# A change to a kernel

A Trainium2 kernel in raw Bass. Each change is traced through the code before it is run; then its result is given, and at the end why.

## The inputs

From the reference program:

~~~python
D_MODEL = 1024
BATCH = 1
SEQ = 512
DEPTH = 1
N_META = 16
BLOCK_Q = 128
RMS_EPS = 1e-6
MLA_HEADS = 16
MLA_Q_RANK = 256
MLA_KV_RANK = 128
MLA_NOPE_DIM = 64
MLA_ROPE_DIM = 32
MLA_V_DIM = 64
MLA_WIDTH = MLA_HEADS * MLA_V_DIM
MLA_SCALE = 1.0 / math.sqrt(MLA_NOPE_DIM + MLA_ROPE_DIM)
ROPE_THETA = 10000.0
FOX_HEADS = 16
FOX_HEAD_DIM = 64
FOX_WIDTH = FOX_HEADS * FOX_HEAD_DIM
FOX_SCALE = 1.0 / math.sqrt(FOX_HEAD_DIM)
IN_SPLITS = (MLA_Q_RANK, MLA_KV_RANK, MLA_ROPE_DIM, MLA_WIDTH,
             FOX_WIDTH, FOX_WIDTH, FOX_WIDTH, FOX_HEADS, FOX_WIDTH,
             D_MODEL, D_MODEL)
IN_WIDTH = sum(IN_SPLITS)
DEPTH_2 = 2
EPS = 1e-6
CONV_WIDTH = 3
A_HEADS = 8
A_HEAD_DIM = 64
A_WIDTH = A_HEADS * A_HEAD_DIM
POOL_WINDOWS = (2, 4, 8, 16)
B_GROUPS = len(POOL_WINDOWS)
B_GROUP_DIM = 128
B_WIDTH = B_GROUPS * B_GROUP_DIM
EVEN_IN = 3 * A_WIDTH + B_WIDTH
EVEN_MIX = A_WIDTH + B_WIDTH
CHUNK = 128
C_HEADS = 8
C_HEAD_DIM = 128
C_WIDTH = C_HEADS * C_HEAD_DIM
def setup_inputs(seed=0):
    out = dict(first_inputs(seed))
    for name, value in second_inputs(seed + 1).items():
        if name != "x":
            out[name + "_2"] = value
    return out
def setup_inputs(seed=0):
    import zlib
    import numpy as np
    out = dict(_drawn_inputs(seed))
    spreads = {}
    factors = {'sgu_norm_2': 4.754, 'b_spatial_2': 3.314, 'b_conv_ffn_2': 6.063}
    for name, (base, spread) in spreads.items():
        noise = np.random.default_rng([zlib.crc32(name.encode()), seed]).standard_normal(out[name].shape)
        drawn = base * np.exp(spread * noise) if base else spread * noise
        out[name] = __import__('jax').numpy.asarray(drawn.astype(out[name].dtype))
    for name, factor in factors.items():
        out[name] = (out[name] * factor).astype(out[name].dtype)
    return out
~~~

## The kernel

This version passes the check below. Parts that the changes do not touch are left out, as marked.

~~~python
from contextlib import ExitStack
import math
import numpy as np
import concourse.bass as bass
from concourse import mybir
F32 = mybir.dt.float32
F32R = mybir.dt.float32r
BF16 = mybir.dt.bfloat16
ACT = mybir.ActivationFunctionType
ALU = mybir.AluOpType
AX = mybir.AxisListType
P = 128
D = 1024
KT = D // P
SEQ = 512
# ... lines 16 to 19 left out
EPS = 1e-6
# ... lines 21 to 26 left out
MLA_SCALE = 1.0 / math.sqrt(NOPE + ROPE)
# ... lines 28 to 39 left out
W_GA = W_ZF + D
W_GB = W_GA + D
# ... lines 42 to 48 stand in the diff
    "pro_act": ("f1", "f2", "f3", "sq1", "kpe", "sq2", "forget", "sd1", "rb1", "hi1", "hi2", "sq3", "sd2",
        "rb2", "hi3"),
# ... lines 51 to 54 left out
SEVEN = ("p1", "p4", "p3", "p2", "p6", "p5", "p7")
OF_LAST = (1, 2)
ORDER = ([(PLAIN, p) for p in (0, 3, 4, 5, 6)] + [(f, p) for f in range(PLAIN + 1, FT) for p in range(7)]
         + [(FT, p) for p in OF_LAST])
NTH = {at: n for n, at in enumerate(ORDER)}
N_PROD = len(ORDER)
N_PAIR = FT - PLAIN
# ... lines 62 to 68 stand in the diff
VEC_ROWS = (("pre_g", 8), ("q_g", 2), ("kv_g", 1), ("post_g", 8), ("mix_g", 16), ("ffn_g", 16),
            ("pool_scale", 4), ("sgu_g", 8), ("conv_a", 12), ("final_g", 8))
# ... lines 71 to 109 left out
def hybrid_blocks_kernel(nc, a, rope_t, consts, out):
    forget_dram = nc.dram_tensor("forget_rows", [HEADS, 2, LEN], F32, kind="Internal").ap()
    with ExitStack() as ctx:
# ... lines 113 to 115 left out
        def sem(name):
            if name not in sems:
                sems[name] = ctx.enter_context(nc.semaphore(name))
            return sems[name]
        ps = ctx.enter_context(nc.psum_tensor("ps", [P, 8 * 512], F32))
        def bank(b, lo=0, hi=512, rows=slice(0, P)):
            return ps[rows, b * 512 + lo:b * 512 + hi]
# ... lines 123 to 125 left out
        wsp = sb("w_split", [P, 2, 2, UNIT], F32R)
# ... lines 127 to 198 left out
        gpad, at = view(tmp, rest, 2, 516)
        cnv, at = view(tmp, at, 2, SEQ)
        hid, at = view(tmp, at, 1, SEQ)
        rbc_ffn, at = view(tmp, at, 1, SEQ)
# ... lines 203 to 228 left out
        def ffn_vec(layer, row, f):
            c = N_VEC + layer * FFN_ROWS + row * FT + f
            return vec[:, c:c + 1] if isinstance(f, int) else vec[:, bass.ds(c, 1)]
        def idx(i):
            return i if isinstance(i, int) else bass.ds(i, 1)
        def loop(eng, n, body):
            body(0, True, n == 1)
            if n > 3:
                with eng.Fori(1, n - 1) as i:
# ... lines 238 to 244 left out
        def w_load(sp, c, parts, i=0, k=0):
            if c >= 2 or k:
                sp.wait_ge(sem("w_lo"), num(c, i, k) - 1)
# ... lines 248 to 270 left out
        def w_hi(act, c, i=0, k=0, kind=None):
            if c >= len(KINDS):
                return
            kind = kind or KINDS[c]
            half = k // 2
            act.wait_ge(sem(f"w_load{c % 2}"), 32 * (c // 2 + 1) + (i * (32 * half) if k else 0))
            if c >= 2:
                act.wait_ge(sem("w_used"), num(c, i, k) - 1)
            pieces = split_pairs(kind, raw[:, c % 2, :], wsp[:, c % 2, HI, :])
            for n, (src, dst) in enumerate(pieces):
                ins = act.copy(dst, src)
            ins.then_inc(sem("w_hi"), 1)
        def w_lo(eng, c, i=0, k=0, kind=None, cuts=1):
            if c >= len(KINDS):
                return
            kind = kind or KINDS[c]
            eng.wait_ge(sem("w_hi"), num(c, i, k) + 1)
            src = split_pairs(kind, raw[:, c % 2, :], wsp[:, c % 2, HI, :])
            dst = split_pairs(kind, raw[:, c % 2, :], wsp[:, c % 2, LO, :])
            n = UNIT // cuts
            for (r, hi), (_, lo) in zip(src, dst):
                if kind == "full" and cuts > 1:
                    for at_ in range(0, UNIT, n):
                        ins = eng.tensor_tensor(lo[:, at_:at_ + n], r[:, at_:at_ + n], hi[:, at_:at_ + n], ALU.subtract)
                else:
                    ins = eng.tensor_tensor(lo, r, hi, ALU.subtract)
            ins.then_inc(sem("w_lo"), 1)
        CUTS = 4
        def w_ready(pe, c, i=0, k=0):
            pe.wait_ge(sem("w_lo"), num(c, i, k) + 1)
# ... lines 301 to 311 left out
        def product_low_last(pe, out_ap, c, moving, ks, start, ready, stop=False):
# ... lines 313 to 321 left out
        def product(pe, out_ap, c, moving, ks=range(KT), start=True, stop=True, n0=0, ready=None):
            last = None
            total = [(k, ws, ms) for k in ks for ws, ms in PASSES]
            for n, (k, ws, ms) in enumerate(total):
                if ready and n % len(PASSES) == 0:
                    ready(k)
                last = pe.matmul(out_ap, w_tile(c, ws, k - n0), moving(k, ms),
                                 start=start and n == 0, stop=stop and n == len(total) - 1,
                                 skip_group_check=True)
            return last
# ... lines 332 to 394 left out
        def act_prologue(act):
# ... lines 396 to 430 left out
            act.activation(fe, fe, ACT.Exp, scale=-1.0).then_inc(sem("pro_act"), 1)
            act.wait_ge(sem("pro_act"), PRO_STEP["pro_act"].index("f2") + 1)
            act.activation(fe, fe, ACT.Ln, bias=1.0).then_inc(sem("pro_act"), 1)
# ... lines 434 to 441 left out
            act.wait_ge(sem("w_used"), PRO + 3)
# ... lines 443 to 447 left out
            act.activation(cqd, bank(6, 0, NQ), ACT.Sqrt, scale=1.0 / (Q_RANK * MLA_SCALE ** 2),
                           bias=EPS / MLA_SCALE ** 2).then_inc(sem("pro_act"), 1)
# ... lines 450 to 454 left out
            act.wait_ge(sem("w_used"), PRO + 4)
# ... lines 456 to 460 left out
            act.activation(sd, bank(7, 0, 5), ACT.Sqrt, scale=1.0 / KV_RANK, bias=EPS).then_inc(sem("pro_act"), 1)
# ... lines 462 to 514 left out
            dve.wait_ge(sem("w_used"), PRO + 1)
# ... lines 516 to 583 left out
        def pe_prologue(pe):
# ... lines 585 to 617 left out
            pe.wait_ge(sem("w_hi"), PRO + 1)
# ... lines 619 to 625 left out
            halves(PRO, (0, 1), (6, 7), 96, (2,)).then_inc(sem("w_used"), 1)
            w_ready(pe, PRO + 1)
            product(pe, bank(2), PRO + 1, u_real).then_inc(sem("w_used"), 1)
            vectors()
            w_ready(pe, PRO + 2)
            product(pe, bank(3), PRO + 2, u_real).then_inc(sem("w_used"), 1)
# ... lines 632 to 640 left out
            halves(PRO + 3, (4, 5), range(3, KT)).then_inc(sem("w_used"), 1)
# ... lines 642 to 765 left out
                ins.then_inc(sem("w_used"), 1)
        def mla_units(s, c):
            return (c + 1, c, c + 2) if isinstance(s, int) and s == 0 else (c, c + 1, c + 2)
        def products_mla(pe, s, c, kk=0, i=0):
# ... lines 770 to 797 left out
                mla_q(pe, 0, qkv, 0).then_inc(sem("w_used" if later else "qn_done"), 1)
# ... lines 799 to 806 left out
            def z(b, c, ks):
                if ks[0] == 0 and later and b == 2:
                    pe.wait_ge(sem("w_hi"), num(c, i, kk) + 1)
# ... lines 810 to 820 left out
                    ins.then_inc(sem("w_used"), 1)
# ... lines 822 to 873 left out
                    ins.then_inc(sem("w_used"), 1)
# ... lines 875 to 888 left out
                    ins.then_inc(sem("w_used"), 1)
# ... lines 890 to 945 left out
        def act_z(act, tile, b, c, kk=0, i=0):
            act.wait_ge(sem("w_used"), num(c, i, kk) + 1)
            z = bank(b) if isinstance(tile, int) else bank(b).rearrange("p (a n) -> p a n", a=1)
            act.activation(big[:, idx(tile), :], z, ACT.Copy, scale=0.5).then_inc(sem("z_read"), 1)
# ... lines 950 to 986 left out
        def old_scores_done(eng, s):
            if not (isinstance(s, int) and s < 2):
                eng.wait_ge(sem("scores"), 8 * s - 8)
# ... lines 990 to 992 left out
                    act.wait_ge(sem("w_used"), num(c, i, kk) + 1)
            else:
                act.wait_ge(sem("w_used"), num(c, i, kk) + 1)
# ... lines 996 to 1012 left out
                    act.wait_ge(sem("w_used"), num(c + 1, i, kk) + 1)
# ... lines 1014 to 1019 left out
            act.wait_ge(sem("w_used"), num(c + 2, i, kk) + 1)
# ... lines 1021 to 1032 left out
                    act.wait_ge(sem("w_used"), num(mla_units(s, c)[0], i, kk) + 1)
# ... lines 1034 to 1211 left out
        def gate(eng, pr):
            eng.wait_ge(sem("z_silu"), pr + 1)
            eng.wait_ge(sem("o_summed"), 2 * pr + 2)
            z = big[:, idx(pr), :]
            o = o_sum[:, 0, :] if isinstance(pr, int) else o_sum
            eng.tensor_tensor(z, o, z, ALU.mult).then_inc(sem("gated"), 1)
# ... lines 1218 to 1227 left out
        def rope_low(eng, s, par, hh):
            eng.wait_ge(sem("rope_hi"), s + 1)
            rows = pe_rows(hh)
            q = q_t[2 * par + hh][rows]
            eng.tensor_tensor(q[:, LO, :], rot[rows, 0, :], q[:, HI, :], ALU.subtract).then_inc(sem("rope_lo"), 1)
# ... lines 1233 to 1321 left out
        def pool_rows(pool, g, par):
            pool.wait_ge(sem("scores"), 8 * (g + PAIRS - 1))
            if isinstance(g, int):
                pool.wait_ge(sem("pm_copied"), 8 * (g + PAIRS - 1))
                pool.wait_ge(sem("w_lo"), C8 + 3 * g + 1)
# ... lines 1327 to 1355 left out
        def pool_step(pool, s, attn, gemm, par, c, kk=0, i=0, nxt=None):
            pr = s - 1
            if isinstance(s, int) and s == 0:
                w_lo(pool, c + 2)
                pool.wait_ge(sem("w_lo"), c + 3)
# ... lines 1361 to 1444 left out
        def pe_mix(pe):
            def body(n, first, last):
                for j in range(2 if first else 0, 4):
# ... lines 1448 to 1451 left out
                    if j < 2:
                        moving = u_real
                    else:
                        moving = lambda k, part, j=j: o_r[:, 8 * (j - 2) + k, part, :]
                    ready = (lambda k: pe.wait_ge(sem("o_lo"), 8 * (j - 2) + k + 1)) if first else None
                    product(pe, bank(j), c, moving, ready=ready).then_inc(sem("w_used"), 1)
# ... lines 1458 to 1467 left out
                    act.wait_ge(sem("w_used"), MIX + j + 1 + 4 * n)
# ... lines 1469 to 1477 left out
                act.wait_ge(sem("w_used"), MIX + 3 + 4 * n)
                w_hi(act, MIX + 4, n, 4, "full")
                act.wait_ge(sem("w_used"), MIX + 4 + 4 * n)
# ... lines 1481 to 1490 left out
        def dve_mix(dve):
# ... lines 1492 to 1496 left out
            dve.wait_ge(sem("w_lo"), MIX + 4)
# ... lines 1498 to 1505 left out
                    dve.wait_ge(sem("w_used"), MIX + j + 3 + 4 * n)
# ... lines 1507 to 1545 left out
            units(1, range(0, 8), 0).then_inc(sem("w_used"), 1)
            pe_final_early(pe)
            units(0, range(8, 16), 1)
            units(0, range(16, FT), 2).then_inc(sem("w_used"), 1)
# ... lines 1550 to 1554 left out
            units(1, range(19, FT), 2).then_inc(sem("w_used"), 1)
            pe_final_half(pe, 1)
        def pe_residual(pe, name, moving, ready, tag, banks_read, order=range(KT)):
# ... lines 1558 to 1560 left out
            def woven():
# ... lines 1562 to 1567 left out
                        ins.then_inc(sem("w_used"), 1)
                    elif k >= KT - 4:
                        product(pe, bank(1), c0 + 1, moving, (k - KT + 4,), start=k == KT - 4, stop=False)
                product(pe, bank(1), c0 + 1, moving, range(3, KT), start=False).then_inc(sem("w_used"), 1)
            def body(i, first, last):
# ... lines 1573 to 1575 left out
                for j in range(2):
# ... lines 1577 to 1584 left out
                            .then_inc(sem("w_used"), 1)
                    else:
                        k0 = 0
                        for m, ks in enumerate(DOWN):
                            c = c0 + 3 * j + m
                            w_ready(pe, c, i, 6)
                            product(pe, bank(j), c, moving, range(k0, k0 + ks), start=m == 0, stop=m == 2, n0=k0,
                                    ready=ready if first and j == 0 else None) \
                                .then_inc(sem("w_used"), 1)
                            k0 += ks
            loop(pe, KT // 2, body)
        def load_residual(sp, name, dram, after_first=None):
# ... lines 1597 to 1616 left out
        def act_residual(act, name, gain, tag):
            c0, per = FIRST[name], res_units(name)
            def body(i, first, last):
                for j in range(2):
                    if tag == "down1" and last and j == 1:
                        act.wait_ge(sem("w_used"), LAST + 1)
# ... lines 1623 to 1627 left out
                        act.wait_ge(sem("w_used"), num(c, i, 2 * per) + 1)
# ... lines 1629 to 1636 left out
                    if gain:
                        hn = h[:, idx(n), :]
                        dst = next_u(tag, n, HI)
                        act.activation(dst, hn, ACT.Copy, scale=vcol(*gain_at(gain, n))).then_inc(sem("hs_hi"), 1)
# ... lines 1641 to 1659 left out
                    dve.wait_ge(sem("w_used"), num(c0 + per * j + per - 1, i, 2 * per) + 1)
# ... lines 1661 to 1709 left out
        def act_stats(act, tag, bc=True, tok=False):
            act.wait_ge(sem("summed"), norms_done(tag))
            if tok:
                act.activation(sstok, bank(6, 0, NQ), ACT.Sqrt, scale=1.0 / D, bias=EPS).then_inc(sem("rms_tok"), 1)
            if bc:
                act.activation(norm_row(tag), bank(7), ACT.Sqrt, scale=1.0 / D, bias=EPS).then_inc(sem("rms"), 1)
# ... lines 1716 to 1733 left out
        def pe_out(pe):
            for n in range(KT):
# ... lines 1736 to 1738 left out
                if n < KT - 1:
                    product(pe, bank(n % 4), OUT + n, u_real,
                            ready=(lambda k: pe.wait_ge(sem("mr_lo"), k + 1)) if n == 0 else None) \
                        .then_inc(sem("w_used"), 1)
                else:
                    product(pe, bank(n % 4), OUT + n, u_real, range(KT - 1), stop=False)
                    pe_token_sums(pe, "out", 6, False)
                    product(pe, bank(n % 4), OUT + n, u_real, (KT - 1,), start=False).then_inc(sem("w_used"), 1)
# ... lines 1747 to 1765 left out
        def act_out(act):
            act.activation(rtok[:, 0:1], ones[:, 0:1], ACT.Sqrt)
            for n in range(KT):
                act.wait_ge(sem("w_used"), OUT + n + 1)
# ... lines 1770 to 1779 left out
            act.activation(sstok, bank(6, 0, NQ), ACT.Sqrt, scale=1.0 / D, bias=EPS).then_inc(sem("rms"), 1)
# ... lines 1781 to 1789 left out
        def dve_out(dve):
# ... lines 1791 to 1801 left out
            def scale(n):
# ... lines 1803 to 1835 left out
        def pe_even(pe):
# ... lines 1837 to 1845 left out
            def low(k):
                h_ready(pe, "e")(k)
# ... lines 1848 to 1851 left out
                        ins.then_inc(sem("w_used"), 1)
# ... lines 1853 to 1865 left out
            pe.wait_ge(sem("w_hi"), EZ + 3)
# ... lines 1867 to 1877 left out
            ins.then_inc(sem("w_used"), 1)
            w_ready(pe, EZ + 3)
            product(pe, bank(3), EZ + 3, u_real).then_inc(sem("w_used"), 1)
            for g in range(GROUPS):
                for j in range(3):
# ... lines 1883 to 1888 left out
                    product(pe, bank(4 + j), conv_unit(g) + j, u_real).then_inc(sem("w_used"), 1)
# ... lines 1890 to 1897 left out
        def act_even(act):
            units = iter(range(EZ + 2, EZ + 4 * GROUPS + 3))
            def hi():
                w_hi(act, next(units))
# ... lines 1902 to 1904 left out
            def first_tap(g):
                act.wait_ge(sem("e_read"), 3 * g + 2)
                act.activation(ecv[:, 0, :], cpad[:, 0, 0:SEQ], ACT.Copy, scale=vcol("conv_a", g)) \
# ... lines 1908 to 1913 left out
            act.activation(sstok, bank(6, 0, NQ), ACT.Sqrt, scale=1.0 / D, bias=EPS).then_inc(sem("rms"), 1)
# ... lines 1915 to 1933 left out
            for q in range(GROUPS):
# ... lines 1935 to 1937 left out
                    act.wait_ge(sem("w_used"), POOL + 1)
                act.activation(mix_r[:, GROUPS + q, HI, :], bank(q), ACT.Copy, scale=vcol("pool_scale", q)) \
# ... lines 1940 to 1949 left out
        def dve_even(dve):
# ... lines 1951 to 1961 left out
            def lo():
                w_lo(dve, next(units))
            def pool_sums(g):
                dve.wait_ge(sem("w_used"), EZ + g + 1)
# ... lines 1966 to 1987 left out
                dve.wait_ge(sem("w_used"), conv_unit(g) + 1)
# ... lines 1989 to 1993 left out
                dve.wait_ge(sem("w_used"), conv_unit(g) + 2)
                dve.tensor_tensor(cv, bank(5), cv, ALU.mult).then_inc(sem("e_read"), 1)
            def conv_taps(g):
                dve.wait_ge(sem("e_t0"), g + 1)
                for tap in (1, 2):
                    link(dve.scalar_tensor_tensor(out=ecv[:, 0, :], in0=cpad[:, 0, tap:tap + SEQ],
                                                  scalar=vcol("conv_a", 4 * tap + g), in1=ecv[:, 0, :],
                                                  op0=ALU.mult, op1=ALU.add))
            def conv_third(g):
                dve.wait_ge(sem("w_used"), conv_unit(g) + 3)
# ... lines 2004 to 2059 left out
        XS = {kind: (xs_u, xs_b, xs_t)[n // 4 + n // 6][:, (n, n, n, n, n - 4, n - 4, 0)[n]] for n, kind in enumerate(X_ORDER)}
        X_STEPS = KT + len(X_ORDER)
        R_BANK, T_BANK, Q_BANK, CONV_BANK = 4, 6, 7, 2
        def pair_of(fs, pos):
            return fs - 1 if pos in OF_LAST else fs
        def later(fs, pos, ahead):
            n = NTH[fs, pos] + ahead
            return ORDER[n] if n < N_PROD else None
        def quarter(layer, gs, name):
            if name == "e":
                return esum[:, gs % 2, :]
            q = QUARTERS.index(name)
            if gs % 2 == PLAIN % 2:
                return raw_b[:, q, :]
            return raw[:, (FIRST["ffn", layer] + q // 2) % 2, q % 2 * QUARTER:(q % 2 + 1) * QUARTER]
        def split_slot(layer, fs, pos, part):
            n = NTH[fs, pos]
            return wsp[:, (FIRST["ffn", layer] + n // 2) % 2, part, n % 2 * QUARTER:(n % 2 + 1) * QUARTER]
        SUMMED = (1, 2)
        COMBINED = ("gate_left", "up_right", "gate_right")
        def summed_to(layer, i, gs, which):
            return num(2 * (N_PAIR * layer + gs - PLAIN) + SUMMED.index(which) + 1, i, 8)
# ... lines 2082 to 2087 left out
        def per_tile(layer, i, fs, back=0):
            return num(FT * layer + fs + 1 - back, i, 4)
        def used(layer, i, fs, pos):
            return num(N_PROD * layer + NTH[fs, pos] + 1, i, 28)
        def loaded(eng, layer, i, gs):
            eng.wait_ge(sem(f"pair_load{gs % 2}"), num(64 * (N_PAIR // 2 * layer + (gs - PLAIN) // 2 + 1), i, 128))
        def low_split(eng, layer, i, fs, pos):
            mine = [a_ for a_ in ORDER if (a_[1] in POOL_LO) == (pos in POOL_LO)]
            per = sum((p in POOL_LO) == (pos in POOL_LO) for p in range(7))
            eng.wait_ge(sem("s_lo_pool" if pos in POOL_LO else "s_lo"),
                        num(len(mine) * layer + mine.index((fs, pos)) + 1, i, 4 * per))
# ... lines 2099 to 2108 stand in the diff
            t = FIRST["ffn", layer]
            gate, up = a["w_ffn_gate_2"][layer], a["w_ffn_up_2"][layer]
            col = gs * P if isinstance(i, int) else sp.snap(i * (4 * P) + gs * P)
            for name in ("u1", "g1", "u2", "g2"):
# ... lines 2113 to 2119 left out
                elif gs % 2 != PLAIN % 2 and name in ("u1", "u2"):
                    sp.wait_ge(sem("w_lo"), t + 2 * PLAIN - (1 if name == "u1" else 0))
# ... lines 2122 to 2126 left out
        def load_ffn(sp, layer):
            c0 = FIRST[("ffn", layer)]
            for f in range(PLAIN):
                for j in range(2):
# ... lines 2131 to 2140 stand in the diff
            sp.wait_ge(sem("fourth_sum"), added_to(layer, 0, FT - 1))
            low_split(sp, layer, 0, FT - 1, 4)
# ... lines 2143 to 2147 left out
        def pe_seventh(pe, layer, i, fs, pos):
            kind, gs = SEVEN[pos], pair_of(fs, pos)
            low_split(pe, layer, i, fs, pos)
            if isinstance(i, int) and gs == PLAIN:
                pe.wait_ge(sem("x_dve"), X_STEPS * layer + KT + X_ORDER.index(kind) + 1)
            if kind == "p1":
                out_ = bank(R_BANK + gs % 2, 0, HT)
                if not (isinstance(i, int) and gs < PLAIN + 2):
                    pe.wait_ge(sem("ffn_a_done"), per_tile(layer, i, gs, 2))
            elif kind == "p2":
                out_ = bank(T_BANK, 0, HT)
                if not (isinstance(i, int) and gs == PLAIN):
                    pe.wait_ge(sem("combined"), combined(layer, i, gs - 1, "gate_left"))
            elif kind == "p5":
                out_ = bank(Q_BANK, 0, HT)
                if not (isinstance(i, int) and gs == PLAIN):
                    pe.wait_ge(sem("combined"), combined(layer, i, gs - 1, "gate_right"))
            elif kind in ("p4", "p3"):
                out_ = bank(R_BANK + gs % 2, 0, HT) if kind == "p4" else bank(Q_BANK, 0, HT)
                pe.wait_ge(sem("combined"), combined(layer, i, gs, "up_right"))
            else:
                out_ = bank(R_BANK + gs % 2, 0, HT)
                pe.wait_ge(sem("snap"), snapped(layer, i, gs, {"p6": 1, "p7": 2}[kind]))
            for kk in range(4):
                for n, (ws, ms) in enumerate(PASSES):
                    ins = pe.matmul(out_, split_slot(layer, fs, pos, ws)[:, kk * P:(kk + 1) * P], XS[kind][:, kk, ms, :],
                                    start=kind in ("p1", "p2", "p5") and kk == 0 and n == 0, stop=kk == 3 and n == 2,
                                    skip_group_check=True)
            ins.then_inc(sem("s_used"), 1)
        def pe_ffn(pe, layer, tag):
            c0 = FIRST[("ffn", layer)]
            def moving(k, part):
                return u_ffn[:, k, part, :]
            for j in range(2 * PLAIN):
                if j == 2:
                    pe.wait_ge(sem("w_hi"), c0 + 3)
                    product_low_last(pe, bank(2), c0 + 2, moving, range(KT), True, lambda: w_ready(pe, c0 + 2), True) \
                        .then_inc(sem("w_used"), 1)
                    continue
# ... lines 2187 to 2193 stand in the diff
            def period(i, fs):
                for pos in range(7):
                    if (fs, pos) in NTH:
                        pe_seventh(pe, layer, i, fs, pos)
            periods(pe, period)
        def act_seventh(act, layer, i, fs, pos):
            kind, gs = SEVEN[pos], pair_of(fs, pos)
            if kind in ("p1", "p2", "p4"):
                loaded(act, layer, i, gs)
            else:
                if kind in ("p5", "p6"):
                    act.wait_ge(sem("summed_w"), summed_to(layer, i, gs, 1 if kind == "p5" else 2))
                else:
                    act.wait_ge(sem("third_sum" if kind == "p7" else "fourth_sum"), added_to(layer, i, gs))
            n = NTH[fs, pos]
            if isinstance(i, int) and n < 4:
                act.wait_ge(sem("w_used"), FIRST["ffn", layer] + 2 * PLAIN - 1 + n // 2)
            else:
                before = ORDER[n - 4]
                act.wait_ge(sem("s_used"), used(layer, i, *before))
            act.copy(split_slot(layer, fs, pos, HI), quarter(layer, gs, WEIGHT_OF[kind])).then_inc(sem("s_hi"), 1)
        def seventh_low(eng, layer, i, fs, pos):
            eng.wait_ge(sem("s_hi"), used(layer, i, fs, pos))
            src = quarter(layer, pair_of(fs, pos), WEIGHT_OF[SEVEN[pos]])
            eng.tensor_tensor(split_slot(layer, fs, pos, LO), src, split_slot(layer, fs, pos, HI), ALU.subtract) \
                .then_inc(sem("s_lo_pool" if pos in POOL_LO else "s_lo"), 1)
# ... lines 2220 to 2222 left out
        X_SOURCE = {"p1": B11, "p2": B21, "p3": B22, "p4": T4, "p5": T1N, "p6": T2, "p7": T3}
        X_SUMMED = {"p5": 1, "p6": 2, "p7": 3, "p4": 4}
        def act_x(act, layer, kind):
            if kind in X_SUMMED:
                act.wait_ge(sem("x_sum"), 4 * layer + X_SUMMED[kind])
            else:
                act.wait_ge(sem("x_dve"), X_STEPS * layer + KT)
            dst = XS[kind][:, :, HI, :]
            ins = act.activation(dst, X_SOURCE[kind], ACT.Copy, scale=-1.0) if kind == "p6" else act.copy(dst, X_SOURCE[kind])
            ins.then_inc(sem("x_hi"), 1)
        def dve_x(dve, layer, kind):
            dve.wait_ge(sem("x_hi"), len(X_ORDER) * layer + X_ORDER.index(kind) + 1)
            hi, lo = XS[kind][:, :, HI, :], XS[kind][:, :, LO, :]
            if kind == "p6":
                ins = dve.scalar_tensor_tensor(out=lo, in0=X_SOURCE[kind], scalar=-1.0, in1=hi, op0=ALU.mult, op1=ALU.subtract)
            else:
                ins = dve.tensor_tensor(lo, X_SOURCE[kind], hi, ALU.subtract)
            ins.then_inc(sem("x_dve"), 1)
        def dve_x_token(dve, layer, ks):
            for k in ks:
                dve.scalar_tensor_tensor(out=x_tok[:, k, :], in0=h[:, k, :], scalar=vcol("ffn_g", KT * layer + k),
                                         in1=rbc_ffn[:, 0, :], op0=ALU.mult, op1=ALU.mult).then_inc(sem("x_dve"), 1)
# ... lines 2245 to 2252 left out
            b = bank(CONV_BANK + fs % 2)
            return b if isinstance(i, int) else b.rearrange("p (a n) -> p a n", a=1)
# ... lines 2255 to 2285 stand in the diff
                    act.wait_ge(sem("ffn_conv"), num(2 * FT * layer + 2 * gs - 2, i, 8))
                act.wait_ge(sem("s_used"), used(layer, i, gs, {1: 0, 2: 4, 3: 6}[which]))
                dst = {1: gpad[:, gs % 2, 2:2 + HT], 2: gpad[:, gs % 2, 2 + HT:2 + SEQ], 3: up2[:, gs % 2, :]}[which]
                act.copy(dst, bank(R_BANK + gs % 2, 0, HT)).then_inc(sem("snap"), 1)
            def first_tap(i, gs):
                act.wait_ge(sem("combined"), combined(layer, i, gs, "gate_left"))
                act.wait_ge(sem("combined"), combined(layer, i, gs, "gate_right"))
                act.wait_ge(sem("ffn_a_lo"), per_tile(layer, i, gs, 2))
                act.activation(bank(CONV_BANK + gs % 2), gpad[:, gs % 2, 0:SEQ], ACT.Copy,
                               scale=ffn_vec(layer, 0, at_tile(act, i, gs))).then_inc(sem("ffn_tap"), 1)
            def pair_silu(i, gs):
                act.wait_ge(sem("ffn_conv"), num(2 * FT * layer + 2 * gs + 2, i, 8))
                act.activation(cnv[:, gs % 2, :], bank(CONV_BANK + gs % 2), ACT.Silu,
                               bias=ffn_vec(layer, 3, at_tile(act, i, gs))).then_inc(sem("ffn_silu"), 1)
            def hidden_hi(i, gs):
                act.wait_ge(sem("ffn_a_done"), per_tile(layer, i, gs))
                act.copy(a_r[:, idx(at_tile(act, i, gs)), HI, :], conv_bank(gs, i)).then_inc(sem("ffn_a_hi"), 1)
            def hi_ahead(i, fs, pos):
                nxt = later(fs, pos, 3)
                if nxt:
                    act_seventh(act, layer, i, *nxt)
            def period(i, fs):
                begun, carried = fs < FT, fs > PLAIN
                if carried:
                    snap(i, fs - 1, 3)
                if fs == FT:
                    act.wait_ge(sem("s_used"), N_PROD * (layer + 1) - 2)
                    w_hi(act, c0 + 2 * PLAIN)
# ... lines 2314 to 2321 stand in the diff
                    hi_ahead(i, fs, 2)
                if begun:
                    hi_ahead(i, fs, 3)
                    if not carried:
                        act_x(act, layer, "p3")
                if carried:
                    first_tap(i, fs - 1)
                if fs == FT:
                    act.wait_ge(sem("s_used"), N_PROD * (layer + 1))
                    w_hi(act, c0 + 2 * PLAIN + 1)
# ... lines 2332 to 2334 left out
                if carried:
                    pair_silu(i, fs - 1)
                if begun:
                    hi_ahead(i, fs, 5)
                    hi_ahead(i, fs, 6)
                if carried:
                    hidden_hi(i, fs - 1)
            periods(act, period)
        def at_tile(eng, i, gs):
            return gs if isinstance(i, int) else 4 * i + gs
        def pool_ffn(pool, layer, tag):
# ... lines 2346 to 2352 stand in the diff
                    low_split(pool, layer, i, gs - 2, 5)
                    pool.wait_ge(sem("summed_w"), summed_to(layer, i, gs - 2, 2))
                pool.tensor_tensor(quarter(layer, gs, "e"), quarter(layer, gs, "u1"), quarter(layer, gs, "u2"), ALU.add) \
                    .then_inc(sem("summed_w"), 1)
            def third_sum(i, gs):
                pool.wait_ge(sem("summed_w"), summed_to(layer, i, gs, 1))
                pool.dma_start(quarter(layer, gs, "u1"), quarter(layer, gs, "g1"), accum_op=ALU.add) \
                    .then_inc(sem("third_sum"), 16)
            def second_sum(i, gs):
                low_split(pool, layer, i, gs, 0)
                pool.wait_ge(sem("third_sum"), added_to(layer, i, gs))
                dst = quarter(layer, gs, "g1")
                pool.tensor_tensor(dst, dst, quarter(layer, gs, "e"), ALU.add).then_inc(sem("summed_w"), 1)
            def fourth_sum(i, gs):
                low_split(pool, layer, i, gs, 4)
# ... lines 2368 to 2382 stand in the diff
                    third_sum(i, fs + 1)
                fourth_sum(i, fs)
                for pos in POOL_LO:
                    seventh_low(pool, layer, i, fs, pos)
                if fs < FT - 1:
                    second_sum(i, fs + 1)
            for fs in range(PLAIN, FT):
                period(0, fs)
        def dve_ffn(dve, layer, tag):
            c0 = FIRST[("ffn", layer)]
            dve_stats(dve, tag)
# ... lines 2394 to 2400 stand in the diff
                for tap in (1, 2):
                    dve.scalar_tensor_tensor(out=c, in0=gpad[:, gs % 2, tap:tap + SEQ],
                                             scalar=ffn_vec(layer, tap, at_tile(dve, i, gs)), in1=c,
                                             op0=ALU.mult, op1=ALU.add).then_inc(sem("ffn_conv"), 1)
                    if tap == 1:
                        dve.wait_ge(sem("ffn_conv"), num(2 * FT * layer + 2 * gs + 1, i, 8))
            def plain_hidden(f):
                dve.wait_ge(sem("ffn_scaled"), PLAIN * layer + f + 1)
# ... lines 2409 to 2415 stand in the diff
            plain_gate(0)
            w_lo(dve, c0 + 2)
            dve_x_token(dve, layer, range(0, 4))
            taps(0, 0, cnv[:, 0, :])
# ... lines 2420 to 2435 stand in the diff
                dve.tensor_tensor(bank(R_BANK + gs % 2, HT, SEQ), bank(Q_BANK, 0, HT), up2[:, gs % 2, :], ALU.add) \
                    .then_inc(sem("combined"), 1)
            def add_gate_left(i, gs):
                dve.wait_ge(sem("snap"), snapped(layer, i, gs, 1))
                dve.wait_ge(sem("s_used"), used(layer, i, gs, 3))
                left = gpad[:, gs % 2, 2:2 + HT]
                dve.tensor_tensor(left, bank(T_BANK, 0, HT), left, ALU.add).then_inc(sem("combined"), 1)
            def add_gate_right(i, gs):
                dve.wait_ge(sem("snap"), snapped(layer, i, gs, 2))
                dve.wait_ge(sem("s_used"), used(layer, i, gs + 1, 2))
                right = gpad[:, gs % 2, 2 + HT:2 + SEQ]
                dve.tensor_tensor(right, bank(Q_BANK, 0, HT), right, ALU.add).then_inc(sem("combined"), 1)
            def hidden(i, gs):
                dve.wait_ge(sem("ffn_silu"), per_tile(layer, i, gs))
                dve.wait_ge(sem("s_used"), used(layer, i, gs + 1, 1))
                dve.wait_ge(sem("combined"), combined(layer, i, gs, "up_right"))
                dve.scalar_tensor_tensor(out=bank(CONV_BANK + gs % 2), in0=bank(R_BANK + gs % 2), scalar=-1.0,
                                         in1=cnv[:, gs % 2, :], op0=ALU.mult, op1=ALU.mult).then_inc(sem("ffn_a_done"), 1)
# ... lines 2454 to 2457 left out
            def lo_ahead(i, fs, pos):
                nxt = later(fs, pos, 3)
                if nxt and nxt[1] not in POOL_LO:
                    seventh_low(dve, layer, i, *nxt)
            def period(i, fs):
                begun, carried = fs < FT, fs > PLAIN
                if carried:
                    add_up_right(i, fs - 1)
                if fs == FT:
                    w_lo(dve, c0 + 2 * PLAIN)
# ... lines 2468 to 2476 stand in the diff
                    hidden_low(i, fs - 2)
# ... lines 2478 to 2481 left out
                if begun:
                    lo_ahead(i, fs, 3)
                    if not carried:
                        dve_x(dve, layer, "p3")
                if carried:
                    taps(i, fs - 1, bank(CONV_BANK + (fs - 1) % 2))
                if fs == FT:
                    w_lo(dve, c0 + 2 * PLAIN + 1)
# ... lines 2490 to 2493 left out
                if carried:
                    hidden(i, fs - 1)
                if begun:
                    lo_ahead(i, fs, 6)
                if fs == FT:
                    hidden_low(i, FT - 1)
            periods(dve, period)
        OV, OU = FIRST["odd_v"], FIRST["odd_u"]
# ... lines 2502 to 2517 left out
        def pe_odd(pe):
# ... lines 2519 to 2537 left out
                ins.then_inc(sem("w_used"), 1)
# ... lines 2539 to 2545 left out
            def u_product(n):
                w_ready(pe, OU + n)
                pe.wait_ge(sem("ov_read"), n + 1) if n < 4 else pe.wait_ge(sem("ou_read"), n - 3)
                product(pe, bank(n % 4), OU + n, u_real).then_inc(sem("w_used"), 1)
# ... lines 2550 to 2566 left out
        def act_odd(act):
            act_stats(act, "down0", bc=True, tok=True)
            for m in range(2 * KT):
                act.wait_ge(sem("w_used"), OV + m + 1)
                w_hi(act, OV + m + 2)
                for n in V_CHUNKS.get(m, ()):
# ... lines 2573 to 2578 left out
                    act.activation(v, bank(4 * half + t), ACT.Gelu, scale=rtok[:, t:t + 1]).then_inc(sem("ov_read"), 1)
# ... lines 2580 to 2584 left out
                if m == 10:
                    act.wait_ge(sem("ssv"), 1)
                    act.activation(ssv, ssv, ACT.Sqrt, scale=1.0 / D, bias=EPS).then_inc(sem("sdv"), 1)
                if 11 <= m < 15:
# ... lines 2589 to 2592 left out
                    act.activation(ws_r[t][:, HI, :], wst[:, 0, :], ACT.Copy, scale=rsv[:, t:t + 1]) \
# ... lines 2594 to 2603 left out
        def dve_odd(dve):
            w_lo(dve, OV + 2)
# ... lines 2606 to 2613 left out
            for m in range(1, 2 * KT):
                w_lo(dve, OV + m + 2)
# ... lines 2616 to 2634 left out
                    dve.wait_ge(sem("w_used"), OU + n + 1)
# ... lines 2636 to 2663 left out
        def h_ready(pe, tag):
            return lambda k: pe.wait_ge(sem("hs"), hs_before(tag) + k + 1)
        FIN_BANK = {(t, half): (2 + t if half == 0 else (6, 7, 2, 3)[t]) for t in range(NQ) for half in range(2)}
        OWN = ((0, 1), (2, 3))
        def store(eng, t, half):
            cols = slice(half * SEQ, (half + 1) * SEQ)
            eng.dma_start(out[t * P:(t + 1) * P, cols], y_out[t][:, cols]).then_inc(sem("stored"), 16)
# ... lines 2671 to 2708 left out
        def act_final(act):
            act.wait_ge(sem("acc_done"), acc_before("down1") + KT - 2)
            for half in range(2):
# ... lines 2712 to 2715 left out
                act.activation(sstok[:, 2 * half:2 * half + 2], token_bank(2 * half, 2 * half + 2), ACT.Sqrt,
                               scale=1.0 / D, bias=EPS).then_inc(sem("rms_tok"), 1)
                act.wait_ge(sem("rtok"), 2 + half)
                act.wait_ge(sem("fin_t"), 1)
                for t in OWN[half]:
                    act.activation(y_out[t][:, 0:SEQ], bank(FIN_BANK[t, 0]), ACT.Copy, scale=rtok[:, t:t + 1]) \
# ... lines 2722 to 2727 left out
                dve.wait_ge(sem("w_used"), LAST + 2 + half)
# ... lines 2729 to 2856 left out
~~~

## The check

Each version is built for the chip and then run in the instruction-level simulator with its race detector on. The run must end, and the outputs must be finite and agree with the reference within bounds. A version can fail by a data race, a semaphore race, a deadlock, NaN or inf, wrong values, a read of memory that it has not written, or a refusal by the build. The simulator fills memory that was never written with NaN and refuses most reads of bytes that still belong to an earlier tile.

## Change 1, to the kernel above

~~~diff
--- before.py
+++ after.py
@@ -42,7 +42,7 @@
 GROUPS = 4
 DFF = 2816
 FT = DFF // P
-PLAIN = 2
+PLAIN = 4
 HT = SEQ // 2
 QUARTER = 4 * P
 PRO_STEP = {
@@ -62,7 +62,7 @@
 POOL_LO = (5, 6)
 WEIGHT_OF = {"p1": "g1", "p2": "g2", "p3": "g2", "p4": "u2", "p5": "e", "p6": "g1", "p7": "u1"}
 QUARTERS = ("g1", "u1", "u2", "g2")
-X_ORDER = ("p1", "p2", "p6", "p5", "p7", "p4", "p3")
+X_ORDER = ("p1", "p2", "p5", "p6", "p7", "p4", "p3")
 DOWN = (8, 8, 6)
 C_HEADS = 8
 UNIT = KT * P
@@ -2099,10 +2099,10 @@
         def periods(eng, period):
             period(0, PLAIN)
             period(0, PLAIN + 1)
-            with eng.Fori(0, 4) as i:
+            with eng.Fori(0, 3) as i:
                 for j in range(4):
                     period(i, PLAIN + 2 + j)
-            for fs in range(PLAIN + 18, FT + 1):
+            for fs in range(PLAIN + 14, FT + 1):
                 period(0, fs)
         def load_pair(sp, layer, i, gs):
             first = gs < PLAIN + 2 and isinstance(i, int)
@@ -2131,10 +2131,10 @@
                     w_load(sp, c0 + 2 * f + j, panel(a["w_ffn_up_2" if j else "w_ffn_gate_2"][layer], f * P))
             load_pair(sp, layer, 0, PLAIN)
             load_pair(sp, layer, 0, PLAIN + 1)
-            with sp.Fori(0, 4) as i:
+            with sp.Fori(0, 3) as i:
                 for j in range(4):
                     load_pair(sp, layer, i, PLAIN + 2 + j)
-            for gs in range(PLAIN + 18, FT):
+            for gs in range(PLAIN + 14, FT):
                 load_pair(sp, layer, 0, gs)
         def down_first(sp, layer, dram):
             c0 = FIRST[("down", layer)]
@@ -2187,7 +2187,12 @@
                 w_ready(pe, c0 + j)
                 if j < 2:
                     pe.wait_ge(sem("h_tile"), hs_before(tag) + KT - 1 + j)
-                product(pe, bank(j), c0 + j, moving, ready=h_ready(pe, tag) if j == 0 else None) \
+                if j >= 4:
+                    if j % 2:
+                        pe.wait_ge(sem("ffn_a_done"), FT * layer + j // 2 - 1)
+                    else:
+                        pe.wait_ge(sem("ffn_g_read"), PLAIN * layer + j // 2 - 1)
+                product(pe, bank(j % 4), c0 + j, moving, ready=h_ready(pe, tag) if j == 0 else None) \
                     .then_inc(sem("w_used"), 1)
                 if j == 0:
                     pe_stats(pe, tag)
@@ -2255,31 +2260,46 @@
         def act_ffn(act, layer, tag):
             c0 = FIRST[("ffn", layer)]
             act_stats(act, tag)
-            act.wait_ge(sem("w_used"), c0 + 1)
-            w_hi(act, c0 + 2)
             def tap(f):
                 act.wait_ge(sem("ffn_g_read"), PLAIN * layer + f + 1)
-                act.activation(cnv[:, f, :], gpad[:, f, 0:SEQ], ACT.Copy, scale=ffn_vec(layer, 0, f)) \
+                if f > 1:
+                    act.wait_ge(sem("ffn_a_done"), FT * layer + f - 1)
+                act.activation(cnv[:, f % 2, :], gpad[:, f % 2, 0:SEQ], ACT.Copy, scale=ffn_vec(layer, 0, f)) \
                     .then_inc(sem("ffn_tap"), 1)
             def silu(f):
                 act.wait_ge(sem("ffn_conv"), 2 * FT * layer + 2 * f + 2)
-                act.activation(cnv[:, f, :], cnv[:, f, :], ACT.Silu, bias=ffn_vec(layer, 3, f)).then_inc(sem("ffn_silu"), 1)
+                act.activation(cnv[:, f % 2, :], cnv[:, f % 2, :], ACT.Silu, bias=ffn_vec(layer, 3, f)).then_inc(sem("ffn_silu"), 1)
             def plain_hi(f):
                 act.wait_ge(sem("ffn_a_done"), FT * layer + f + 1)
                 act.copy(a_r[:, f, HI, :], hid[:, 0, :]).then_inc(sem("ffn_a_hi"), 1)
+            def plain_unit(j):
+                act.wait_ge(sem("w_used"), c0 + j - 1)
+                w_hi(act, c0 + j)
+            plain_unit(2)
             tap(0)
             silu(0)
-            w_hi(act, c0 + 3)
+            plain_unit(3)
             plain_hi(0)
+            plain_unit(4)
             act_x(act, layer, "p1")
+            tap(1)
+            silu(1)
             act_x(act, layer, "p2")
-            tap(1)
+            plain_unit(5)
+            act_x(act, layer, "p5")
+            plain_hi(1)
+            plain_unit(6)
+            tap(2)
+            silu(2)
+            act_x(act, layer, "p6")
+            plain_unit(7)
+            act_x(act, layer, "p7")
+            plain_hi(2)
+            act_x(act, layer, "p4")
             act_seventh(act, layer, 0, *ORDER[0])
-            act_x(act, layer, "p6")
+            tap(3)
             act_seventh(act, layer, 0, *ORDER[1])
-            act_x(act, layer, "p5")
-            silu(1)
-            act_x(act, layer, "p7")
+            silu(3)
             act_seventh(act, layer, 0, *ORDER[2])
             def snap(i, gs, which):
                 if which < 3:
@@ -2314,8 +2334,7 @@
                 if begun:
                     hi_ahead(i, fs, 0)
                     if not carried:
-                        plain_hi(1)
-                        act_x(act, layer, "p4")
+                        plain_hi(PLAIN - 1)
                     snap(i, fs, 1)
                 if carried and begun:
                     hi_ahead(i, fs, 1)
@@ -2346,7 +2365,7 @@
             pool.wait_ge(sem("rbc"), norms_done(tag))
             def scaled(f):
                 pool.wait_ge(sem("ffn_silu"), FT * layer + f + 1)
-                pool.tensor_tensor(cnv[:, f, :], cnv[:, f, :], rbc_ffn[:, 0, :], ALU.mult).then_inc(sem("ffn_scaled"), 1)
+                pool.tensor_tensor(cnv[:, f % 2, :], cnv[:, f % 2, :], rbc_ffn[:, 0, :], ALU.mult).then_inc(sem("ffn_scaled"), 1)
             def first_sum(i, gs):
                 loaded(pool, layer, i, gs)
                 if not (isinstance(i, int) and gs < PLAIN + 2):
@@ -2368,15 +2387,17 @@
                 pool.wait_ge(sem("summed_w"), summed_to(layer, i, gs, 2))
                 pool.dma_start(quarter(layer, gs, "g2"), quarter(layer, gs, "g1"), accum_op=ALU.add) \
                     .then_inc(sem("fourth_sum"), 16)
-            first_sum(0, PLAIN)
-            third_sum(0, PLAIN)
             scaled(0)
             pool_x(pool, layer, 0)
             pool_x(pool, layer, 1)
-            second_sum(0, PLAIN)
             scaled(1)
             pool_x(pool, layer, 2)
             pool_x(pool, layer, 3)
+            scaled(2)
+            first_sum(0, PLAIN)
+            third_sum(0, PLAIN)
+            second_sum(0, PLAIN)
+            scaled(3)
             def period(i, fs):
                 if fs < FT - 1:
                     first_sum(i, fs + 1)
@@ -2394,7 +2415,7 @@
             dve.memset(gpad[:, :, 0:2], 0.0)
             def plain_gate(f):
                 dve.wait_ge(sem("w_used"), c0 + 2 * f + 1)
-                dve.tensor_tensor(gpad[:, f, 2:2 + SEQ], bank(2 * f), rbc_ffn[:, 0, :], ALU.mult) \
+                dve.tensor_tensor(gpad[:, f % 2, 2:2 + SEQ], bank(2 * (f % 2)), rbc_ffn[:, 0, :], ALU.mult) \
                     .then_inc(sem("ffn_g_read"), 1)
             def taps(i, gs, c):
                 dve.wait_ge(sem("ffn_tap"), per_tile(layer, i, gs))
@@ -2409,7 +2430,7 @@
                 dve.wait_ge(sem("w_used"), c0 + 2 * f + 2)
                 if f:
                     dve.wait_ge(sem("ffn_a_lo"), FT * layer + f)
-                dve.tensor_tensor(hid[:, 0, :], bank(2 * f + 1), cnv[:, f, :], ALU.mult).then_inc(sem("ffn_a_done"), 1)
+                dve.tensor_tensor(hid[:, 0, :], bank(2 * (f % 2) + 1), cnv[:, f % 2, :], ALU.mult).then_inc(sem("ffn_a_done"), 1)
             def plain_low(f):
                 dve.wait_ge(sem("ffn_a_hi"), FT * layer + f + 1)
                 dve.tensor_tensor(a_r[:, f, LO, :], hid[:, 0, :], a_r[:, f, HI, :], ALU.subtract).then_inc(sem("ffn_a_lo"), 1)
@@ -2420,16 +2441,29 @@
             dve_x_token(dve, layer, range(4, KT))
             w_lo(dve, c0 + 3)
             plain_hidden(0)
+            plain_low(0)
+            plain_gate(1)
+            w_lo(dve, c0 + 4)
             dve_x(dve, layer, "p1")
-            plain_low(0)
+            taps(0, 1, cnv[:, 1, :])
             dve_x(dve, layer, "p2")
-            plain_gate(1)
-            taps(0, 1, cnv[:, 1, :])
+            w_lo(dve, c0 + 5)
+            plain_hidden(1)
+            plain_low(1)
+            dve_x(dve, layer, "p5")
+            plain_gate(2)
+            w_lo(dve, c0 + 6)
+            taps(0, 2, cnv[:, 0, :])
+            dve_x(dve, layer, "p6")
+            w_lo(dve, c0 + 7)
+            plain_hidden(2)
+            plain_low(2)
+            dve_x(dve, layer, "p7")
+            dve_x(dve, layer, "p4")
+            plain_gate(3)
             seventh_low(dve, layer, 0, *ORDER[0])
-            dve_x(dve, layer, "p6")
+            taps(0, 3, cnv[:, 1, :])
             seventh_low(dve, layer, 0, *ORDER[1])
-            dve_x(dve, layer, "p5")
-            dve_x(dve, layer, "p7")
             seventh_low(dve, layer, 0, *ORDER[2])
             def add_up_right(i, gs):
                 dve.wait_ge(sem("snap"), snapped(layer, i, gs, 3))
@@ -2468,9 +2502,8 @@
                 if begun:
                     lo_ahead(i, fs, 0)
                     if not carried:
-                        plain_hidden(1)
-                        plain_low(1)
-                        dve_x(dve, layer, "p4")
+                        plain_hidden(PLAIN - 1)
+                        plain_low(PLAIN - 1)
                 if carried and begun:
                     lo_ahead(i, fs, 1)
                 if carried and fs > PLAIN + 1:
~~~

### Trace

1. The hunks, in order.
 - `PLAIN` goes from 2 to 4. With FT = 2816 // 128 = 22, this moves ORDER, NTH, N_PROD, N_PAIR, and the slots and counts derived from them.
 - `X_ORDER` puts p5 before p6, which moves their XS slots and the `x_hi`/`x_dve` counts.
 - `periods` and the pair loads: three loop trips, tail from PLAIN + 14.
 - `pe_ffn`: units j = 4..7, banks `j % 4`, waits on `ffn_a_done` and `ffn_g_read`.
 - `act_ffn`: `f % 2` in cnv and gpad, a new wait in `tap`, `plain_unit`, a new order, and p4 moved ahead of the periods.
 - `pool_ffn`: cnv `f % 2`, four `scaled` calls, the first sums moved later.
 - `dve_ffn`: gpad, banks and cnv by `f % 2`, a new order, and the period-4 head reduced to the last plain tile.

2. Loop cover. Periods are 4 and 5, then i = 0..2 with 6..9 as base, giving 6..17, then 18..22. Loads are 4, 5, 6..17, 18..21. Each loop trip covers four tiles, 28 products and two loads per parity, matching `num(..., i, 28)` and `num(..., i, 128)`. N_PAIR = 18, so nine pairs per parity and layer. Counts agree.

3. Do units 4..7 overwrite a bank still being read? j = 4 writes bank 0 after `ffn_g_read` >= PLAIN*layer + 1, which is `plain_gate(0)` having read bank 0. j = 5 writes bank 1 after `ffn_a_done` >= FT*layer + 1, the read by `plain_hidden(0)`. j = 6 (bank 2) waits for 2 gates and j = 7 (bank 3) for 2 hiddens. Each wait names the previous reader of that bank.

4. Reuse of gpad, cnv and hid. `plain_gate(2)` writes gpad 0; on the DVE it follows `taps(0, 0, ...)`, which waited for ACT's tap 0, and `plain_hidden(0)`, which waited for `scaled(0)`, behind silu 0 and `ffn_conv` 2. So both readers are finished. `tap(2)` writes cnv 0 after `ffn_a_done` 1, the last reader; `tap(3)` waits for 2. `plain_hidden(f)` waits for `ffn_a_lo` f, and `plain_low` itself waited for `ffn_a_hi`, so hid is free. All three buffers close.

5. Do the conv banks collide with the plain banks? `first_tap` for gs = 4 writes bank 2. ACT's own `tap(3)` earlier waited for `ffn_g_read` 4, so `plain_gate(3)` has read that bank. For gs = 5 it writes bank 3 behind `ffn_a_lo` >= 4, which follows `plain_hidden(3)`. No overlap. `pair_silu` on cnv 0 and 1 sits behind the same `ffn_a_lo` 3 and 4.

6. X tables. ACT issues p1, p2, p5, p6, p7, p4, then p3; the DVE uses the same order, as does X_ORDER, so `x_hi` and `x_dve` count the right kinds. p5, p6, p7, p4 need `x_sum` 1, 2, 3, 4, and the pool makes two sums after `scaled(0)` and two after `scaled(1)`. silu 0 and 1 stand ahead of those needs on ACT. The memory under xs_u, xs_b and xs_t is in lines left out; whether p4's earlier write matters cannot be read there.

7. Is there a cycle in the prologue? ACT ORDER[0] waits for `w_used` t + 7 (unit 6), which needs two gates and the DVE's `w_lo(c0 + 6)`; both come earlier. `second_sum` needs the DVE's low part of ORDER[0], behind ACT's high part. ORDER[2] (p6) needs `second_sum` and `w_used` t + 8; unit 7 needs `ffn_a_done` 2, also earlier. `scaled(3)` follows `second_sum`, and `silu(3)` needs the DVE taps after ORDER[0]. No cycle in the printed lines.

8. The front boundary of the split slots. `split_slot` uses `(FIRST["ffn", layer] + n // 2) % 2`. Products n = 0, 1 take slot t % 2 after unit t + 6 was used; n = 2, 3 take the other after unit t + 7. Those are the units that last held the slots. This boundary holds because 2*PLAIN stays even.

9. The back boundary depends on another number. N_PROD = 5 + 7*17 + 2 = 126; with the old PLAIN it was 5 + 7*19 + 2 = 140. The last two products, (22, 1) and (22, 2), are now n = 124 and 125: 124 // 2 = 62, even, so they read `wsp` slot t % 2. Before, they were 138 and 139: 69, odd, slot (t + 1) % 2.

10. What writes slot t % 2 at the end? In ACT's period FT:
 `act.wait_ge(sem("s_used"), N_PROD * (layer + 1) - 2)` then `w_hi(act, c0 + 2 * PLAIN)`.
 For layer 0 the wait is 124, so products 0..123 are done and 124, 125 are not covered. Unit c0 + 8 has slot (c0 + 8) % 2 = c0 % 2 = t % 2. `w_hi` copies into `wsp[:, c % 2, HI, :]`, the whole unit. That is the slot where products 124 and 125 have their high halves, in quarters 0 and 1. In the old version unit c0 + 4 had the even slot and the unfinished products the odd one.

11. Does another wait close this? Inside `w_hi` there is `w_load`, and `w_used` >= c - 1, which asks for unit c0 + 6; neither concerns `s_used` 125 or 126. The earlier `snap(i, fs - 1, 3)` waits for position 6 of tile 21, n = 123, hence `s_used` 124 again. On PE, product 124 (p4) waits for its low split and for `combined` up_right of tile 21. It does not wait for `w_hi`, and nothing makes ACT wait for PE to finish 124. The `N_PROD * (layer + 1)` wait appears only before the second `w_hi`, for unit c0 + 9.

12. The low half as well: the DVE runs `add_up_right`, then `w_lo(dve, c0 + 2 * PLAIN)`, which waits for `w_hi` and writes LO of the same slot. PE may still be reading low halves of 124 and 125. The Trainium skill's architecture page states that engines run in parallel and synchronize only through semaphores, so PE's reads and these writes are unordered. Layer 1 has N_PROD*2 - 2 = 250, but `n` restarts per layer, so the same slots collide.

13. Raw staging at the end: the odd pair's u1 and g1 lie in raw slot t % 2 and u2, g2 in the other, unchanged by the even shift of PLAIN. `down_first` waits for `fourth_sum` and a low split before its printed gap; the rest is left out.

14. Weighing. Banks, gpad, cnv, counts and queue order hold where printed. The fault at the end of each FFN layer is present on every schedule: ACT overwrites split weights which two pending matmul groups read, with no semaphore between. Overwritten weights could also give wrong values, but the missing order is met first by the race detector. The forecast is a data race on `wsp` at period FT of layer 0.

Verdict before the run: it fails with a data race (chance of passing: 5 in 100).

### Result

The version failed with a data race.

~~~text
RaceCondition: Single-core race (core 0)
READ(w_split) without proper synchronization with prior op WRITE(w_split) which is Activation instruction #1093, but this READ is only synchronized with Activation instructions through #1092.
Prior Instruction I-5109 : ACT TensorCopy wait:S[w_used]>=124 out=[dt.float32r@w_split_set+2048:[[4096, 128], [1, 1024]]] in=[dt.float32@w_raw_set+1024:[[2048, 128], [1, 1024]]]  update:S[w_hi]++1
Current Instruction I-14891 :  PE Matmult wait:S[combined]>=53 out=[dt.float32@ps_set+2560:[[4096, 128], [1, 256]]] in=[dt.float32r@xs_b_53_set+2048:[[4096, 128], [1, 256]], dt.float32r@w_split_set+2048:[[4096, 128], [1, 128]]] start_tensor_calc=False stop_tensor_calc=False tile_size=(128, 128) tile_position=(0, 0) 
~~~

## Trying a fix

Steps 9 to 11 found this fault. ACT's copy, reported with `w_used` >= 124, is `w_hi` of unit c0 + 8 = 125, slot 1, offset 2048. PE's read there, with `combined` >= 53, bank 5 and `xs_b`, is product 124, p4 of tile 21. A repair can make that copy wait for products 124 and 125.

~~~diff
--- before.py
+++ after.py
@@ -2330,5 +2330,5 @@
                     snap(i, fs - 1, 3)
                 if fs == FT:
-                    act.wait_ge(sem("s_used"), N_PROD * (layer + 1) - 2)
+                    act.wait_ge(sem("s_used"), N_PROD * (layer + 1))
                     w_hi(act, c0 + 2 * PLAIN)
                 if begun:
~~~

The wait becomes 126 for layer 0 and 252 for layer 1, so both products are finished before the high copy, and the DVE's low write follows `w_hi`. A new deadlock is unlikely: products 124 and 125 need their splits, made a period earlier, and `combined` 53 from `add_up_right`, which precedes the DVE's `w_lo` and needs only the earlier `snap`. The remaining risk is a second fault in the left-out down-projection loads or in layer 1. Chance of passing: 86 in 100.

The patched version passed the check.

The run bears out the forecast: the race is gone and none that it hid appears, though the patched version was not run on a chip. The patch cures the fault with no more order than slot t % 2 needs, and gives up the overlap of unit c0 + 8's split with products 124 and 125. The wait before unit c0 + 9 is now redundant. That the splits come "a period earlier" rests partly on left-out lines: of the calls for these products, only `hi_ahead(i, fs, 5)` is printed.

## Why change 1 failed

The deciding rule is the one from the Trainium skill's architecture page: engines are ordered only through semaphores, so a count two short leaves two products open. Before the change parity protected these lines: the two open products held the other slot from the unit being split. A chip can be harmed too: nothing there keeps `w_hi` from overwriting weights still to be multiplied.

The trace in hindsight. The cause was right, and steps 9 to 11 decided it. The "even" and "odd" slots of step 10 hold only as counted from `t`: in the reported run c0 is 117, so slot `t % 2` is slot 1. The low-half collision of step 12 follows from the code but was not reported; the patched version closes it as well, since `w_lo` waits for `w_hi`. The passing run also agrees with steps 3 to 5 and 7, and shows that the xs memory left open in step 6 and the raw staging left open in step 13 raise no objection in the simulator.

To carry over. When a constant changes the length of a list whose positions pick buffer slots, recompute the slots of the last entries by the code's own formula. Here that is `n // 2` modulo 2, which changed although both lengths, 140 and 126, are even. Compare those slots with the slot that the next phase overwrites, and with exactly which entries the hand-over wait covers.
